# A change to a kernel

A Trainium2 kernel in raw Bass. Each change is traced through the code before it is run; then its result is given, and at the end why.

## The inputs

From the reference program:

~~~python
D_MODEL = 1024
BATCH = 1
SEQ = 256
DEPTH = 2
GRID_W = 64
CTX_LEN = 256
HEAD_DIM = 64
ROPE_THETA = 10000.0
NORM_EPS = 1e-6
Q_BLOCK = 128
NEG_INF = -1e30
ADA_CHUNKS = 6
NA_HEADS = 8
NA_WIN_H = 8
NA_WIN_W = 16
DIFF_HEADS = 4
DIFF_V_DIM = 2 * HEAD_DIM
GQA_Q_HEADS = 8
GQA_KV_HEADS = 2
GQA_GROUP = GQA_Q_HEADS // GQA_KV_HEADS
MLA_HEADS = 8
MLA_NOPE = 64
MLA_ROPE = 32
MLA_QK = MLA_NOPE + MLA_ROPE
MLA_V = 64
MLA_Q_RANK = 256
MLA_KV_RANK = 128
D_FF = 2816
N_EXPERTS = 8
TOP_K = 2
D_FF_EXPERT = 3584
MOE_BLOCK = 128
N_EVEN = (DEPTH + 1) // 2
N_ODD = DEPTH // 2
EVEN_COLS = (NA_HEADS * HEAD_DIM, NA_HEADS * HEAD_DIM, NA_HEADS * HEAD_DIM,
             DIFF_HEADS * 2 * HEAD_DIM, DIFF_HEADS * 2 * HEAD_DIM, DIFF_HEADS * DIFF_V_DIM)
ODD_COLS = (GQA_Q_HEADS * HEAD_DIM, GQA_KV_HEADS * HEAD_DIM, GQA_KV_HEADS * HEAD_DIM,
            MLA_Q_RANK, MLA_KV_RANK, MLA_ROPE)
EVEN_IN = sum(EVEN_COLS)
ODD_IN = sum(ODD_COLS)
~~~

The reference program's inputs, by name, type and shape:

~~~text
x: float32 [1, 256, 1024]
c: float32 [1, 1024]
ctx: float32 [1, 256, 1024]
c_ctx: float32 [1024]
ada_w: float32 [2, 1024, 6144]
ada_b: float32 [2, 6144]
norm1_g: float32 [2, 1024]
norm2_g: float32 [2, 1024]
ev_w_in: float32 [1, 1024, 3072]
ev_w_out: float32 [1, 1024, 1024]
na_q_g: float32 [1, 64]
na_k_g: float32 [1, 64]
na_rpb: float32 [1, 8, 15, 31]
diff_q_g: float32 [1, 64]
diff_k_g: float32 [1, 64]
diff_lq1: float32 [1, 64]
diff_lk1: float32 [1, 64]
diff_lq2: float32 [1, 64]
diff_lk2: float32 [1, 64]
diff_subln_g: float32 [1, 128]
ffn_w_gate: float32 [1, 1024, 2816]
ffn_w_up: float32 [1, 1024, 2816]
ffn_w_down: float32 [1, 2816, 1024]
od_w_in: float32 [1, 1024, 1184]
od_w_out: float32 [1, 1024, 1024]
gqa_q_g: float32 [1, 64]
gqa_k_g: float32 [1, 64]
mla_cq_g: float32 [1, 256]
mla_w_uq: float32 [1, 256, 768]
mla_ckv_g: float32 [1, 128]
mla_w_ukv: float32 [1, 128, 1024]
mla_q_g: float32 [1, 96]
mla_k_g: float32 [1, 96]
moe_router: float32 [1, 1024, 8]
moe_w1: float32 [1, 8, 1024, 3584]
moe_w3: float32 [1, 8, 1024, 3584]
moe_w2: float32 [1, 8, 3584, 1024]
~~~

## The kernel

This version passes the check below. Parts that the changes do not touch are left out, as marked.

~~~python
import math
from contextlib import ExitStack
import numpy as np
import concourse.bass as bass
from concourse import mybir
F32 = mybir.dt.float32
F32R = mybir.dt.float32r
I32 = mybir.dt.int32
ALU = mybir.AluOpType
ACT = mybir.ActivationFunctionType
AX = mybir.AxisListType
P = 128
D = 1024
KT = D // P
S_LAT = 256
S_ALL = 512
# ... lines 17 to 27 left out
NE = 8
# ... lines 29 to 55 left out
VEC_N = _o
# ... lines 57 to 96 left out
    def after(self, ins):
        ins.then_inc(self.sem, 1)
        self.n += 1
        self.eng.wait_ge(self.sem, self.n if self.reg is None else self.reg * self.per + self.n)
def build_kernel(nc, a, out):
    with ExitStack() as ctx:
        def sb(name, shape, dt=F32):
            return ctx.enter_context(nc.sbuf_tensor(name, shape, dt))
        def sem(name):
            return ctx.enter_context(nc.semaphore(name))
        xT = sb("xT", [P, KT, S_ALL])
        cst = sb("cst", [P, CST_N])
        vec = sb("vec", [P, VEC_N])
# ... lines 110 to 113 left out
        ng = sb("ng", [P, 2, 2, KT])
        ada = sb("ada", [P, 2, 48, 2])
        amod = sb("amod", [P, 2, 2, KT, 2])
# ... lines 117 to 128 left out
        rtr = sb("rtr", [P, KT, NE])
# ... lines 130 to 133 left out
        with ExitStack() as scope:
            bt = scope.enter_context(nc.sbuf_tensor("bt", [P, 8, 6, GRID_W], F32))
# ... lines 136 to 138 left out
        with ExitStack() as early:
# ... lines 140 to 142 left out
            scr = early.enter_context(nc.sbuf_tensor("scr", [P, 11, 512], F32))
        with ExitStack() as scope:
            ring3r = scope.enter_context(nc.sbuf_tensor("ring3_high", [P, SLOT], F32R))
            scope.enter_context(nc.sbuf_tensor("heads_kept", [P, 12288], F32))
            h0l = scope.enter_context(nc.sbuf_tensor("h0l", [P, KT, S_ALL], F32R))
            scope.enter_context(nc.sbuf_tensor("h0h_kept", [P, KT, S_ALL], F32))
            scope.enter_context(nc.sbuf_tensor("squares_kept", [P, 2, 512], F32))
            scr_hi = scope.enter_context(nc.sbuf_tensor("scr_high", [P, FU], F32R))
        with ExitStack() as dense:
            dense.enter_context(nc.sbuf_tensor("ring3_kept", [P, SLOT], F32))
# ... lines 153 to 155 left out
            hTh = dense.enter_context(nc.sbuf_tensor("hTh", [P, KT, S_ALL], F32R))
            dense.enter_context(nc.sbuf_tensor("scr_kept", [P, 6, 512], F32))
            fsb = dense.enter_context(nc.sbuf_tensor("fsb", [P, FU], F32R))
        assert 16384 == (KT + 2 * HALF_T[0]) * S_ALL
        with ExitStack() as scope:
            scope.enter_context(nc.sbuf_tensor("below_values", [P, SLOT + 8192], F32))
# ... lines 162 to 178 left out
        ps = [ctx.enter_context(nc.psum_tensor(f"ps{b}", [P, 512], F32)) for b in range(8)]
# ... lines 180 to 202 left out
        h0raw = area(8192, KT, S_ALL)
# ... lines 204 to 229 left out
        rt, rstd = scr[:, 4, :], scr[:, 5, :]
# ... lines 231 to 255 left out
        at = {nj: g for g, nj in enumerate(order)}
# ... lines 257 to 270 left out
        s_vec = sem("gains_and_router_loaded")
# ... lines 272 to 277 left out
        ada_tr = sem("modulation_rows_turned")
        ada_rd = sem("modulation_turns_taken")
        w_hi = sem("projection_weights_high_ready")
        w_lo = sem("projection_weights_low_ready")
        n00_low = sem("n00_low_parts_ready")
# ... lines 283 to 292 left out
        gain_rd = sem("gains_prepared")
        lam_in = sem("lambda_dots_ready")
        lam_ex = sem("lambda_exps_ready")
        norm = {}
        for nm in ("n00", "n01", "n10"):
            norm[nm] = {k: sem(f"{nm}_{k}") for k in ("square", "summed", "root", "scaled", "ready")}
# ... lines 299 to 303 left out
        for nm in ("L0", "L1"):
            proj[nm] = {k: sem(f"proj{nm}_{k}") for k in
# ... lines 306 to 308 left out
        for nm in ("A0", "A1"):
            att[nm] = {k: sem(f"att{nm}_{k}") for k in
# ... lines 311 to 313 left out
        for nm in ("O0", "O1"):
            outp[nm] = {k: sem(f"out{nm}_{k}") for k in ("done", "added")}
# ... lines 316 to 425 left out
        def piece(g, i):
            return rslot(g)[:, i * FU:(i + 1) * FU]
        def piece_hi(c, i):
            if c % 2 == 1:
                return ring3r[:, i * FU:(i + 1) * FU]
            return fsa[:, i, :] if i < 3 else scr_hi[:, :]
        def piece_lo(c, i):
            return ring012r[:, slot_of(at["W0", c]), i * FU:(i + 1) * FU]
# ... lines 434 to 470 left out
        for v, (c, t, hh) in enumerate(sequence):
            b = v % 4
            tb = tn[v % 3]
            ts = slice(t * P, (t + 1) * P)
# ... lines 475 to 541 left out
        for us in units.values():
# ... lines 543 to 551 left out
        def att_plan(layer):
            diffs, heads = [], []
            tiles = range(4) if layer == 0 else range(2)
            for t in tiles:
# ... lines 556 to 558 left out
                for p in range(4):
                    qs = slice(t * P, (t + 1) * P)
                    lo, hi = slice(0, 64), slice(64, 128)
                    if layer == 0:
# ... lines 563 to 566 left out
                        heads.append(dict(kind="head", t=t, nk=nk, col=p * P, last=(p == 3), half=0,
                                          q=[QT0[0][r, p, qs] for r in (lo, hi)],
                                          k=[QT0[1][r, p, k0:512] for r in (lo, hi)],
                                          bias=[bt[:, 2 * p + e, 2 - 2 * t:6 - 2 * t, :] if t < 2 else None
# ... lines 571 to 573 left out
                    else:
                        kv = p // 2
                        diffs.append(dict(kind="head", t=t, nk=nk, col=p * P, last=(p == 3), half=0,
                                          q=[QcT[r, p, qs] for r in (lo, hi)], k=[KcT[r, kv, :] for r in (lo, hi)],
                                          bias=[None, None],
# ... lines 579 to 619 left out
        def _(sp):
# ... lines 621 to 627 left out
            sp.dma_start(xT[:, :, 0:S_LAT], a["xT"].rearrange("(k p) n -> p k n", p=P)).then_inc(s_x, 16)
            sp.dma_start(xT[:, :, S_LAT:S_ALL], a["ctxT"].rearrange("(k p) n -> p k n", p=P)).then_inc(s_x, 16)
# ... lines 630 to 633 left out
            for g, (nm, j) in enumerate(order):
                if nm == "F0" and 2 <= j <= 4:
                    n0, n1 = ((0, 6), (6, 12), (12, NI))[j - 2]
                    sp.wait_ge(z_set, 1)
                    for z in range(2):
                        sp.dma_start(xs_rows[:, n0:n1, 512 * z:512 * z + 512],
                                     zeros.unsqueeze(1).to_broadcast([P, n1 - n0, 512])).then_inc(s_zero, 16)
                if (nm, j) == ("F0", 5):
                    for z in range(2):
                        sp.dma_start(ys[(NE - 1) * CAP:, :].rearrange("(n p) d -> p n d", p=P)[:, :, 512 * z:512 * z + 512],
                                     zeros.unsqueeze(1).to_broadcast([P, NE + 1, 512])).then_inc(s_zero, 16)
# ... lines 645 to 649 left out
                elif nm == "F0":
                    if j == 0:
                        sp.wait_ge(outp["O0"]["done"], 4)
                    load(g, slot3(g, 256)[:, 0:KT, :], cols(a["ffn_w_gate"], 256 * j, 256))
                    load(g, slot3(g, 256)[:, KT:2 * KT, :], cols(a["ffn_w_up"], 256 * j, 256), wait=False)
                elif nm == "D0":
                    r0 = (j // 4) * HALF_T[0] * P
                    rows = slice(r0, r0 + HALF_T[j // 4] * P)
# ... lines 658 to 701 left out
            for i in range(4):
                sp.wait_ge(m_add, 4 + i + 1)
                sp.dma_start(outk[:, 2 * i:2 * i + 2, :], xT[:, 2 * i:2 * i + 2, 0:S_LAT]).then_inc(s_out, 16)
            sp.wait_ge(s_out, 64)
        @block.gpsimd
        def _(pool):
# ... lines 708 to 714 stand in the diff
                    if not un["groups"]:
                        continue
                    if un.get("c") == "kv":
                        continue
                    pool.wait_ge(s["taken"], un["x"] + 1)
                    for gr in un["groups"]:
                        nh, hd = gr["nh"], gr["hd"]
                        gb = gr["gain"].unsqueeze(1).to_broadcast([P, nh, hd])
# ... lines 723 to 733 left out
                        pool.tensor_tensor(va, x, cos.unsqueeze(1).to_broadcast([P, nh, rl]), ALU.mult)
# ... lines 735 to 737 left out
                        for c in range(2):
                            for ax in range(2):
                                ins = pool.tensor_tensor(b4[:, :, ax, c, :], x4[:, :, ax, 1 - c, :],
                                                         s4[:, ax, c, :].unsqueeze(1).to_broadcast([P, nh, q]), ALU.mult)
# ... lines 742 to 762 left out
                        pool.wait_ge(s["rotary_ready"], rotary_of[t])
            def att_pool(nm):
                s, pl = att[nm], plans[nm]
                for jb in pl["pairs"]:
                    i = jb["pair"]
                    pool.wait_ge(s["inverse"], i + 1)
                    for e in range(2 if jb["kind"] == "head" else 1):
# ... lines 770 to 775 stand in the diff
            for rr in range(2):
                for h in range(8):
                    off = (h * RPB_DR + 1 - rr) * RPB_ROW + GRID_W - 1
                    pool.dma_start(bt[rr * 64:rr * 64 + 64, h, :, :],
                                   bass.AP(rp.tensor, off, [[2 * GRID_W - 2, 64], [RPB_ROW, 6], [1, 64]])).then_inc(s_bt, 16)
            att_pool("A0")
            pool.wait_ge(att["A0"]["turned"], plans["A0"]["banks"])
            pool.memset(zeros, 0.0).then_inc(z_set, 1)
            for f in range(FT):
# ... lines 785 to 787 left out
                pool.tensor_tensor(hidl[:, kept(f), :], hbuf[f % 2], hidh[:, kept(f), :].bitcast(F32), ALU.subtract)\
# ... lines 789 to 819 left out
        def _(act):
            ch = Chain(act, a_step)
            act.dma_start(adab[:, :, :].rearrange("p a b -> p (a b)"), a["adab"]).then_inc(s_cst, 16)
            act.dma_start(ng[:, :, :, :].rearrange("p a b c -> p (a b c)"), a["ng"]).then_inc(s_cst, 16)
# ... lines 824 to 827 left out
            def root(nm, nt, summed=1):
                s = norm[nm]
# ... lines 830 to 832 left out
            def proj_act(nm, between=lambda x: None):
                s = proj[nm]
                def squares(un):
                    v = un["v"]
                    act.wait_ge(s["done"], un["x"] + 1)
# ... lines 838 to 843 left out
                def root(un):
# ... lines 845 to 851 left out
                    for gr in un["groups"]:
                        ins = act.activation(rt8[:, v % 4, o:o + gr["nh"]], ss[:, v % 4, o:o + gr["nh"]], ACT.Sqrt,
                                             bias=eps[:, 0:1], scale=1.0 / gr["hd"])
# ... lines 855 to 867 left out
                us = units[nm]
                for x in range(len(us) + (3 if nm == "L0" else 1)):
# ... lines 870 to 877 left out
                    if late and nm == "L0":
                        store(us[x - 3])
                    between(x)
                return store
            def att_act(nm, between=lambda i: None):
                s, pl = att[nm], plans[nm]
                for i in range(NSTEP[nm]):
                    if nm == "A0" and i == ROOT_STEP:
                        act.wait_ge(s["ored"], 4)
                        act.activation(rt8[:, 0:2, :], ss[:, 0:2, :], ACT.Sqrt, bias=eps[:, 0:1], scale=1.0 / P)\
                           .then_inc(s["oroot"], 1)
                    jb = job_at(pl, i - LAG_TURN)
                    if jb is not None:
                        for e in range(2 if jb["kind"] == "head" else 1):
                            act.wait_ge(s["turned"], jb["banks0"] + e + 1)
                            if jb["kind"] == "sub":
                                act.activation(hTh[:, 4:8, jb["t"] * P:(jb["t"] + 1) * P],
                                               ps[4][:, :].rearrange("p (a b) -> p a b", b=P), ACT.Copy)\
# ... lines 896 to 900 left out
                            act.activation(probT[2 * (n % 2) + e][:, 0:jb["nk"]], ps[4 + e][:, 0:jb["nk"]], ACT.Copy)\
                               .then_inc(s["copied"], 1)
                    jb = job_at(pl, i)
                    if is_pair(jb):
                        n = jb["pair"]
                        for e in range(2):
# ... lines 907 to 910 left out
                            act.activation(prob[2 * (n % 3) + e][:, 0:jb["nk"]],
                                           ps[jb["sbank"] + e][:, 0:jb["nk"]], ACT.Exp, bias=nmx[:, c:c + 1], scale=1.0,
# ... lines 913 to 915 left out
                    if jb is not None and jb["last"]:
# ... lines 917 to 919 left out
                        if jb["kind"] == "diff":
                            act.activation(O0[:, t, 512:1024], bank[:, :], ACT.Copy)
# ... lines 922 to 924 left out
                        else:
                            act.activation((hTh if nm == "A0" else hT)[:, 4 * jb["half"]:4 * jb["half"] + 4, t * P:(t + 1) * P],
                                           bank[:, :].rearrange("p (a b) -> p a b", b=P), ACT.Copy).then_inc(s["out"], 1)
            act.wait_ge(s_x, 32)
            for k in range(KT):
                if k >= 4:
                    act.wait_ge(norm["n00"]["summed"], k - 3)
# ... lines 932 to 950 stand in the diff
                    act.wait_ge(slot_full[slot_of(g)], 16 * loads_upto(g))
# ... lines 952 to 961 stand in the diff
            def between(x):
                c = x // 4
                if x % 4 == 3 and c < 6:
                    act.wait_ge(ada_used, RING + c + 1)
                    act.wait_ge(ada_tr, RING + c)
                    act.activation(adar0, ps[6][:, :], ACT.Copy).then_inc(ada_row, 1)
                if x % 4 in (1, 2) and c < 5:
                    for i in (2 * (x % 4) - 2, 2 * (x % 4) - 1):
                        weights_hi(c + 1, i)
            proj_act("L0", between)
            def output_hi(h, i):
                if i == 0:
                    g = at["O0", h]
                    act.wait_ge(slot_full[slot_of(g)], 16 * loads_upto(g))
                act.activation(o_piece_hi(h, i), o_piece(h, i), ACT.Copy).then_inc(o_hi, 1)
# ... lines 977 to 982 left out
            def unit_high(u):
# ... lines 984 to 988 left out
                act.activation(unit_parts(u)[0], w, ACT.Copy).then_inc(f_hi, 1)
            for d in range(KT):
# ... lines 991 to 997 left out
                for c in range(2):
                    tc = slice(c * S_LAT, (c + 1) * S_LAT)
                    ins = act.activation(xa0[:, d, tc], xT[:, d, tc], ACT.Copy, scale=amod[:, 0, 1, d, c:c + 1])
                ins.then_inc(n_xa, 1)
            act.wait_ge(norm["n01"]["summed"], 1)
            act.activation(rt8[:, 0, 0:4], ps[6][:, 0:4], ACT.Sqrt, bias=eps[:, 0:1], scale=1.0 / D)\
               .then_inc(norm["n01"]["root"], 1)
            for k in range(KT):
                act.wait_ge(norm["n01"]["scaled"], k + 1)
                for c in range(2):
                    tc = slice(c * S_LAT, (c + 1) * S_LAT)
                    act.activation(hTh[:, k, tc], hraw[:, k, tc], ACT.Identity, bias=ada[:, 0, 24 + k, c:c + 1])\
                       .then_inc(norm["n01"]["ready"], 1)
            unit_high(4)
            for u in range(UF, NUF + UF + 1):
                if 5 <= u < NUF:
                    unit_high(u)
                if u - UF in up_at:
                    f = up_at[u - UF]
                    act.wait_ge(mul_rd, 2 + f + 1)
                    act.activation(hidh[:, kept(f), :], hbuf[f % 2], ACT.Copy).then_inc(f_hh, 1)
# ... lines 1019 to 1034 left out
            act.wait_ge(norm["n10"]["summed"], 1)
            act.activation(rt8[:, 0, 0:4], ps[6][:, 0:4], ACT.Sqrt, bias=eps[:, 0:1], scale=1.0 / D)\
               .then_inc(norm["n10"]["root"], 1)
            for c in range(2):
                for k in range(KT):
                    act.wait_ge(norm["n10"]["scaled"], KT * c + k + 1)
                    hv = hT[:, k, c * S_LAT:(c + 1) * S_LAT]
                    act.activation(hv, hv, ACT.Identity, bias=ada[:, 1, k, c:c + 1]).then_inc(norm["n10"]["ready"], 1)
            def between(x):
# ... lines 1044 to 1047 left out
                if i == 0:
                    act.activation(ro[:, 7, 1, :], ps[6][:, 0:NE], ACT.Copy).then_inc(sb_rd, 1)
                else:
                    act.activation(shift_b[:, (i - 1) * 512:i * 512], ps[8 - i][:, :], ACT.Copy).then_inc(sb_rd, 1)
# ... lines 1052 to 1056 left out
            def unit_hi(u, base):
# ... lines 1058 to 1061 left out
                act.activation(whi[:, u % URING, :], mslot[(u // 4) % MRING][:, (u % 4) * UNIT:(u % 4 + 1) * UNIT],
                               ACT.Copy).then_inc(m_hi, 1)
            for d in range(KT):
                act.wait_ge(outp["O1"]["added"], d + 1)
                act.activation(xa[:, d, :], xT[:, d, 0:S_LAT], ACT.Copy, scale=amod[:, 1, 1, d, 0:1]).then_inc(xa_rd, 1)
                if d == 3:
                    act.wait_ge(outp["O1"]["done"], 4)
# ... lines 1069 to 1084 left out
            def item_act(n, last):
                for h in range(NU):
# ... lines 1087 to 1097 left out
                    if last and h in (73, 74, 75, 76):
# ... lines 1099 to 1101 left out
                        act.activation(pick[c][t], pick[c][t], ACT.Copy, scale=R(1)[:, c, t:t + 1]).then_inc(c_scaled, 1)
# ... lines 1103 to 1108 left out
                act.activation(ytok[:, 0:512], ps[0][:, :], ACT.Copy).then_inc(m_ya, 1)
                if last:
                    act.wait_ge(m_pe, last_n * NU + NU)
                    act.activation(ytok[:, 512:1024], ps[1][:, :], ACT.Copy).then_inc(m_yb, 1)
# ... lines 1113 to 1119 left out
        def _(dve):
# ... lines 1121 to 1131 left out
            adam = ada[:, :, :, :].rearrange("p l m c -> p (l m) c")
            adabm = adab[:, :, :].rearrange("p l m -> p (l m)")
# ... lines 1134 to 1151 left out
            def acc_take(n):
# ... lines 1153 to 1155 left out
                dve.tensor_tensor(adam[:, ms, 0:nq], ps[6 + n % 2][:, 0:8].rearrange("p (m c) -> p m c", c=2)[:, :, 0:nq],
                                  adabm[:, ms].unsqueeze(2).to_broadcast([P, 4, nq]), ALU.add).then_inc(take_rd, 1)
            def ada_take(c):
                dve.wait_ge(ada_tr, RING + c + 1)
                ms = slice(16 + 4 * c, 20 + 4 * c)
                dve.tensor_tensor(adam[:, ms, :], ps[7][:, 0:8].rearrange("p (m c) -> p m c", c=2),
                                  adabm[:, ms].unsqueeze(2).to_broadcast([P, 4, 2]), ALU.add).then_inc(take_rd, 1)
            def mod(l, w, nc_=2):
                ch.after(dve.scalar_tensor_tensor(out=amod[:, l, w, :, 0:nc_], in0=ada[:, l, 24 * w + 8:24 * w + 16, 0:nc_],
                                                  scalar=1.0, in1=ng[:, w, l, :].unsqueeze(2).to_broadcast([P, KT, nc_]),
                                                  op0=ALU.add, op1=ALU.mult))
            def norm_recip(nm, nt):
                dve.wait_ge(norm[nm]["root"], 1)
                ch.after(dve.reciprocal(rstd[:, 0:nt], rt[:, 0:nt]))
            def proj_dve(nm, between=lambda x: None):
                s, us = proj[nm], units[nm]
                def take(x, un):
                    if un["copies"]:
                        if un["groups"]:
                            dve.wait_ge(s["squared"], un["v"] + 1)
                        else:
                            dve.wait_ge(s["done"], x + 1)
# ... lines 1178 to 1199 left out
                def second(un):
# ... lines 1201 to 1206 left out
                    if un.get("c") == "kv":
# ... lines 1208 to 1212 left out
                        dve.tensor_tensor(gr["dst"][:, :, MLA_NOPE:MLA_QK],
                                          krt[:, un["t"], :].unsqueeze(1).to_broadcast([P, 4, MLA_ROPE]),
                                          by_head.to_broadcast([P, 4, MLA_ROPE]), ALU.mult).then_inc(s["keys_scaled"], 1)
# ... lines 1216 to 1246 left out
            def att_dve(nm):
                s, pl = att[nm], plans[nm]
                for i in range(NSTEP[nm] + 1):
# ... lines 1250 to 1258 left out
                                ch.after(dve.tensor_tensor(b3, b3, jb["bias"][e], ALU.add))
# ... lines 1260 to 1262 left out
                    if jb is not None and jb["kind"] == "diff":
# ... lines 1264 to 1266 left out
                        dve.wait_ge(s["scaled"], jb["scales"])
# ... lines 1268 to 1279 left out
                    elif jb is not None:
# ... lines 1281 to 1283 left out
                        ch.after(dve.tensor_tensor(o3, o3, r4.unsqueeze(2).to_broadcast([P, 4, P]), ALU.mult))
                        dve.tensor_tensor(o3, o3, vv("diff_subln_g").unsqueeze(1).to_broadcast([P, 4, P]),
# ... lines 1286 to 1295 left out
                    if jb is not None and jb["kind"] == "sub":
                        ts = slice(jb["t"] * P, (jb["t"] + 1) * P)
                        dve.wait_ge(s["copied"], jb["banks"])
                        dve.tensor_tensor(outl[:, 4:8, ts], v3(ps[4][:, :], P), hTh[:, 4:8, ts].bitcast(F32), ALU.subtract)\
                           .then_inc(sub_lo, 1)
                    jb = job_at(pl, i - LAG_PV - 1)
                    if nm == "A0" and jb is not None and jb["last"] and jb["kind"] == "head":
                        ts = slice(jb["t"] * P, (jb["t"] + 1) * P)
                        dve.wait_ge(s["out"], jb["t"] + 1)
                        dve.tensor_tensor(outl[:, 0:4, ts], v3(ps[6 + jb["group"] % 2][:, :], P),
                                          hTh[:, 0:4, ts].bitcast(F32), ALU.subtract).then_inc(out_lo, 1)
# ... lines 1307 to 1310 left out
            def out_dve(nm, l, nc_, after, between=lambda d: None):
                s = outp[nm]
                nt = nc_ * S_LAT
                for d in range(KT):
                    dve.wait_ge(s["done"], d + 1)
                    for c in range(nc_):
                        tc = slice(c * S_LAT, (c + 1) * S_LAT)
                        ins = dve.scalar_tensor_tensor(out=xT[:, d, tc], in0=ps[d % 4][:, tc],
                                                       scalar=ada[:, l, 16 + d, c:c + 1], in1=xT[:, d, tc],
# ... lines 1320 to 1322 left out
                    x = xT[:, d, 0:nt]
                    ch.after(dve.tensor_tensor(sq[min(d, 1)][:, 0:nt], x, x, ALU.mult))
                    if d:
                        ins = dve.tensor_tensor(sq[0][:, 0:nt], sq[0][:, 0:nt], sq[1][:, 0:nt], ALU.add)
                        if d == KT - 1:
                            ins.then_inc(norm[after]["square"], 1)
                        else:
# ... lines 1330 to 1335 stand in the diff
            ch.after(dve.tensor_scalar(vv("mla_q_g"), vv("mla_q_g"), float(MLA_QK) ** -0.5, None, ALU.mult))
            dve.tensor_tensor(vv("mla_q_g")[:, 0:MLA_NOPE], vv("mla_q_g")[:, 0:MLA_NOPE], vv("mla_k_g")[:, 0:MLA_NOPE],
                              ALU.mult)
            dve.tensor_scalar(vv("diff_subln_g"), vv("diff_subln_g"), 1.0 - LAM_INIT, None, ALU.mult).then_inc(gain_rd, 1)
            dots = tn[2]
# ... lines 1341 to 1372 stand in the diff
                if x % 4 == 1 and c >= 1:
                    ada_take(c - 1)
                if x % 4 in (1, 2) and c < 5:
                    for i in (2 * (x % 4) - 2, 2 * (x % 4) - 1):
                        weights_lo(c + 1, i)
                if x == 22:
                    bias_dve()
# ... lines 1380 to 1382 left out
            mod(0, 1)
            att_dve("A0")
            def unit_low(u):
                hi, lo = unit_parts(u)
                dve.wait_ge(f_hi, u + 1)
                dve.tensor_tensor(lo, unit_src[u][1], hi.bitcast(F32), ALU.subtract).then_inc(f_lo, 1)
# ... lines 1389 to 1392 left out
            def modulate(v):
                n = chunk_at.get(v - v % 4)
                if v == first_unit("D0", 7):
# ... lines 1396 to 1398 left out
                    mod(1, 1, 1)
# ... lines 1400 to 1403 left out
                if v == first_unit("F0", 6):
                    dve.wait_ge(take_rd, 13)
                    mod(1, 0)
# ... lines 1407 to 1412 left out
            s, o = norm["n01"], outp["O0"]
            for d in range(KT):
                dve.wait_ge(o["done"], d + 1)
                for c in range(2):
                    tc = slice(c * S_LAT, (c + 1) * S_LAT)
                    ins = dve.scalar_tensor_tensor(out=xT[:, d, tc], in0=ps[d % 4][:, tc], scalar=ada[:, 0, 16 + d, c:c + 1],
                                                   in1=xT[:, d, tc], op0=ALU.mult, op1=ALU.add)
                ins.then_inc(o["added"], 1)
                dve.wait_ge(o["added"], d + 1)
                x = xT[:, d, :]
# ... lines 1423 to 1438 left out
            for k in range(KT + 1):
                if k < KT:
                    dve.wait_ge(n_xa, k + 1)
                    dve.tensor_tensor(hraw[:, k, :], xa0[:, k, :], ps[7][:, :], ALU.mult).then_inc(s["scaled"], 1)
                for c in range(2 if k else 0):
                    tc = slice(c * S_LAT, (c + 1) * S_LAT)
                    dve.wait_ge(s["ready"], 2 * (k - 1) + c + 1)
                    dve.scalar_tensor_tensor(out=hTl[:, k - 1, tc], in0=hraw[:, k - 1, tc],
                                             scalar=ada[:, 0, 24 + k - 1, c:c + 1], in1=hTh[:, k - 1, tc].bitcast(F32),
                                             op0=ALU.add, op1=ALU.subtract).then_inc(n01_low, 1)
# ... lines 1449 to 1490 left out
            for c in range(2):
                tc = slice(c * S_LAT, (c + 1) * S_LAT)
                for k in range(KT):
                    dve.wait_ge(n_xa, KT + k + 1)
                    dve.tensor_tensor(hT[:, k, tc], xa0[:, k, tc], ps[7][:, tc], ALU.mult).then_inc(s["scaled"], 1)
            proj_dve("L1")
            att_dve("A1")
            def unit_lo(u, base):
                dve.wait_ge(m_hi, u + 1 if base is None else base * NU + (u + 1))
                dve.tensor_tensor(wlo[:, u % URING, :], mslot[(u // 4) % MRING][:, (u % 4) * UNIT:(u % 4 + 1) * UNIT],
                                  whi[:, u % URING, :].bitcast(F32), ALU.subtract).then_inc(m_lo, 1)
            for d in range(KT):
                dve.wait_ge(outp["O1"]["done"], d + 1)
                dve.scalar_tensor_tensor(out=xT[:, d, 0:S_LAT], in0=ps[d % 2][:, 0:S_LAT], scalar=ada[:, 1, 16 + d, 0:1],
                                         in1=xT[:, d, 0:S_LAT], op0=ALU.mult, op1=ALU.add).then_inc(outp["O1"]["added"], 1)
# ... lines 1506 to 1536 left out
            dve.tensor_tensor(ro[:, 7, 0, 0:2], col[1], col[0], ALU.subtract).then_inc(rt_ein, 1)
# ... lines 1538 to 1565 left out
            def tokens_low(n):
                for hh in range(2):
                    dve.wait_ge(m_xh, hh + 1 if n is None else n * 2 + (hh + 1))
                    dve.tensor_tensor(xgr[:, 1, 4 * hh:4 * hh + 4, :], v3(ps[4 + hh][:, :], CAP),
                                      xgr[:, 0, 4 * hh:4 * hh + 4, :].bitcast(F32), ALU.subtract).then_inc(m_xl, 1)
            def last_choices():
# ... lines 1572 to 1578 left out
                dve.tensor_scalar(R(6)[:, :, 0], R(13)[:, :, NE - 1], thr, None, ALU.subtract).then_inc(bidx_rd, 1)
# ... lines 1580 to 1586 left out
            def item_dve(n, last):
                for h in range(NU):
# ... lines 1589 to 1596 left out
                    if h % 8 == 5 and 0 <= j < 7:
                        dve.wait_ge(m_hh, n * 7 + (j + 1))
                        hs = slice(QF * j, QF * j + QF)
                        dve.tensor_tensor(hidr[:, 1, hs, :], v3(ps[2 + j % 2][:, :], CAP),
                                          hidr[:, 0, hs, :].bitcast(F32), ALU.subtract).then_inc(m_hl, 1)
                    if h == 67 and not last:
                        tokens_low(n + 1)
                    if last and h == 67:
                        dve.wait_ge(m_pgt, 1)
                        dve.tensor_copy(pgT[:, :], ps[2][:, 0:S_LAT]).then_inc(m_pg, 1)
# ... lines 1607 to 1611 left out
            def add(bank, i):
                for q in range(2):
                    d = 2 * i + q
                    ins = dve.scalar_tensor_tensor(out=xT[:, d, 0:S_LAT], in0=ps[bank][:, q * S_LAT:(q + 1) * S_LAT],
                                                   scalar=ada[:, 1, 40 + d, 0:1], in1=xT[:, d, 0:S_LAT],
# ... lines 1617 to 1634 left out
        def _(pe):
            def arrived(g):
                pe.wait_ge(slot_full[slot_of(g)], 16 * loads_upto(g))
            def keep_busy(n, bank):
                for _ in range(n):
                    pe.matmul(ps[bank][:, :], fsa[:, 0, 0:P], fsa[:, 0, 0:512], start=True, stop=True)
            def norm_pe(nm, nth, bank, fill):
                s = norm[nm]
# ... lines 1643 to 1651 left out
                for t in range(4):
                    ins = pe.matmul(ps[7][:, t * P:(t + 1) * P], rs8[:, 0, t:t + 1].to_broadcast([P, P]), ident,
# ... lines 1654 to 1662 left out
                        ins = pe.matmul(bank[32 * q:32 * q + 32, :], scond[:, k, :], w[:, k, :],
                                        start=(r == 0), stop=(r == 1))
                ins.then_inc(ada_used, 1)
            def ada_turn(n, rows, c0):
                pe.wait_ge(ada_row, n + 1)
                for q in range(4):
# ... lines 1669 to 1677 stand in the diff
                        pe.wait_ge(s_cst, 48)
# ... lines 1679 to 1684 stand in the diff
                for m in range(4):
                    for q in range(nq):
                        c = 2 * m + q
                        ins = pe.matmul(ps[6 + n % 2][:, c:c + 1], acc[:, 2 * par + q, m * P:(m + 1) * P], ones[:, 0:1],
                                        start=True, stop=True)
                ins.then_inc(sum_rd, 1)
            def split3x(bank, xh, xl, wh, wl, first, last):
                pe.matmul(bank, xh, wh, start=first, stop=False)
                pe.matmul(bank, xh, wl, start=False, stop=False)
                return pe.matmul(bank, xl, wh, start=False, stop=last)
            def proj_pe(nm, between=lambda x: None):
                s, us = proj[nm], units[nm]
# ... lines 1697 to 1705 left out
                        w = src.shape[1]
                        ins = pe.transpose(ps[4 + v % 2][0:w, c * P:(c + 1) * P], src, ident)
                    ins.then_inc(s["turned"], 1)
                for x in range(len(us) + (LAGT if nm == "L0" else 0)):
                    if x < len(us):
                        un = us[x]
# ... lines 1712 to 1729 stand in the diff
                            if x == 0:
                                for k in range(KT):
                                    pe.wait_ge(norm["n10"]["ready"], k + 1)
                                    for q in us[0:2]:
                                        ins = pe.matmul(ps[q["bank"]][:, 0:q["width"]], q["lhs"][k], q["w"][k],
                                                        start=(k == 0), stop=(k == KT - 1))
                                        if k == KT - 1:
                                            ins.then_inc(s["done"], 1)
                            elif un["needs"]:
                                pe.wait_ge(s["stored"], un["needs"])
                            else:
                                pe.wait_ge(norm["n10"]["ready"], KT if un["t"] < 2 else 2 * KT)
                        if nm == "L1" and x >= 2:
# ... lines 1743 to 1745 left out
                            ins.then_inc(s["done"], 1)
                    if x >= LAGT and us[x - LAGT]["groups"]:
                        if nm == "L1":
                            between(x)
                        turn(us[x - LAGT])
# ... lines 1751 to 1753 left out
            def att_pe(nm, ahead=lambda i: None, between=lambda i: None):
                s, pl = att[nm], plans[nm]
                for i in range(NSTEP[nm]):
# ... lines 1757 to 1767 left out
                    if jb is not None:
# ... lines 1769 to 1771 left out
                        for e in range(2 if jb["kind"] == "head" else 1):
# ... lines 1773 to 1778 left out
                            else:
                                pe.wait_ge(s["scaled"], jb["scales"] - 1 + e)
# ... lines 1781 to 1808 left out
            def out0_tile(d, ks):
                h = d // 4
                for k in ks:
                    ws = slice(k % 2 * 512 + d % 4 * P, k % 2 * 512 + (d % 4 + 1) * P)
# ... lines 1813 to 1817 left out
                for k in ks:
                    ws = slice(k % 2 * 512 + d % 4 * P, k % 2 * 512 + (d % 4 + 1) * P)
                    ins = pe.matmul(ps[d % 4][:, :], o_piece_hi(h, k // 2)[:, ws], outl[:, k, :], start=False, stop=(k == 3))
                return ins
            def out_pe(nm, an, nt, nb, between=lambda d: None):
# ... lines 1823 to 1825 left out
                for d in range(KT):
# ... lines 1827 to 1835 left out
                    ins.then_inc(s["done"], 1)
                    between(d)
            pe.wait_ge(s_ones, 1)
            for k in range(KT):
                pe.wait_ge(norm["n00"]["square"], k + 1)
                pe.matmul(ps[6][:, :], ones[:, :], sq[k % 4], start=(k == 0), stop=(k == KT - 1))\
                  .then_inc(norm["n00"]["summed"], 1)
# ... lines 1843 to 1869 left out
            for d in range(KT):
# ... lines 1871 to 1875 left out
                out0_tile(d, range(4)).then_inc(outp["O0"]["done"], 1)
# ... lines 1877 to 1969 left out
            def router_tile(d):
                pe.wait_ge(xa_rd, d + 1)
                for t in range(2):
                    ts = slice(t * P, (t + 1) * P)
# ... lines 1974 to 2022 left out
            def item_pe(n, last):
                for h in range(NU):
# ... lines 2025 to 2029 left out
                    if c < 14:
# ... lines 2031 to 2034 left out
                        for k in range(2):
                            kk = 2 * part4 + k
                            ws = slice(k * 512, (k + 1) * 512)
# ... lines 2038 to 2041 left out
                    else:
# ... lines 2043 to 2046 left out
                        for z in range(2):
                            ws = slice(z * 512, z * 512 + 512)
# ... lines 2049 to 2105 left out
        "ng": tiles(np.stack([x["norm1_g"], x["norm2_g"]])).reshape(P, 32),
# ... lines 2107 to 2123 left out
~~~

## The check

Each version is built for the chip and then run in the instruction-level simulator with its race detector on. The run must end, and the outputs must be finite and agree with the reference within bounds. A version can fail by a data race, a semaphore race, a deadlock, NaN or inf, wrong values, a read of memory that it has not written, or a refusal by the build. The simulator fills memory that was never written with NaN and refuses most reads of bytes that still belong to an earlier tile. The race detector takes semaphore waits and drains, with what follows from them, as order. Queue order serves between TensorE's matmuls and transposes, except in the row-tile case below; on another engine it does not order a compute instruction's write after an earlier compute instruction's read, whatever the distance. It also counts as data races, when nothing orders them, two engines on one PSUM bank and 32-partition quadrant, reads included; two matmuls from different row tiles of one tiling mode into one bank and quadrant; and two Pool instructions in which different Q7 cores both read or both write the same 16 partitions, the cores being counted from each operand's start partition. A wait on an engine's compute instruction covers its earlier compute instructions. Most reads of SBUF or PSUM bytes last written under another tensor's name are refused, padding included.

## Change 1, to the kernel above

~~~diff
--- before.py
+++ after.py
@@ -708,7 +708,6 @@
             ch = Chain(pool, p_step)
             pool.memset(scond[:, :, :], 0.0).then_inc(s_czero, 1)
             pool.memset(ones[:, :], 1.0).then_inc(s_ones, 1)
-            pool.wait_ge(gain_rd, 1)
             def rotate(nm):
                 s = proj[nm]
                 for un in units[nm]:
@@ -770,6 +769,13 @@
                         c = (2 * i + e) % 64
                         pr = prob[2 * (i % 3) + e][:, 0:jb["nk"]]
                         pool.tensor_scalar(pr, pr, rsum[:, c:c + 1], 1.0, ALU.mult, ALU.mult).then_inc(s["scaled"], 1)
+            pool.wait_ge(ada_rd, 2)
+            for c in range(2):
+                for k in range(KT):
+                    tc = slice(c * S_LAT, (c + 1) * S_LAT)
+                    pool.tensor_scalar(h0raw[:, k, tc], h0raw[:, k, tc], amod[:, 0, 0, k, c:c + 1], ada[:, 0, k, c:c + 1],
+                                       ALU.mult, ALU.add).then_inc(norm["n00"]["scaled"], 1)
+            pool.wait_ge(gain_rd, 1)
             rotate("L0")
             rp = a["rpb"]
             pool.wait_ge(proj["L0"]["done"], 20)
@@ -932,19 +938,17 @@
                 act.activation(sq[k % 4], xT[:, k, :], ACT.Square).then_inc(norm["n00"]["square"], 1)
             act.wait_ge(eps_set, 1)
             root("n00", S_ALL, KT)
-            act.dma_start(vec[:, :], a["vec"].partition_broadcast(P)).then_inc(s_vec, 16)
-            act.dma_start(rtr[:, :, :], a["moe_router"].rearrange("(k p) n -> p k n", p=P)).then_inc(s_vec, 16)
             for j in range(4):
                 act.wait_ge(ada_used, j + 1)
                 if j >= 2:
                     act.wait_ge(ada_tr, j - 1)
                 act.activation(adar[j % 2], ps[j % 2][:, :], ACT.Copy).then_inc(ada_row, 1)
-            def tokens_hi(c):
-                for k in range(KT):
-                    tc = slice(c * S_LAT, (c + 1) * S_LAT)
-                    act.wait_ge(norm["n00"]["scaled"], KT * c + k + 1)
-                    act.activation(hTh[:, k, tc], h0raw[:, k, tc], ACT.Identity, bias=ada[:, 0, k, c:c + 1])\
-                       .then_inc(norm["n00"]["ready"], 1)
+            act.dma_start(vec[:, :], a["vec"].partition_broadcast(P)).then_inc(s_vec, 16)
+            act.dma_start(rtr[:, :, :], a["moe_router"].rearrange("(k p) n -> p k n", p=P)).then_inc(s_vec, 16)
+            def tokens_hi(c, k):
+                tc = slice(c * S_LAT, (c + 1) * S_LAT)
+                act.wait_ge(norm["n00"]["scaled"], KT * c + k + 1)
+                act.activation(hTh[:, k, tc], h0raw[:, k, tc], ACT.Copy).then_inc(norm["n00"]["ready"], 1)
             def weights_hi(c, i):
                 g = at["W0", c]
                 if i == 0:
@@ -952,10 +956,12 @@
                 if c >= 2:
                     act.wait_ge(proj["L0"]["done"], 4 * (c - 2) + 4)
                 act.activation(piece_hi(c, i), piece(g, i), ACT.Copy).then_inc(w_hi, 1)
-            tokens_hi(0)
-            for i in range(4):
-                weights_hi(0, i)
-            tokens_hi(1)
+            for k in range(KT):
+                if k % 2 == 0:
+                    weights_hi(0, k // 2)
+                tokens_hi(0, k)
+            for k in range(KT):
+                tokens_hi(1, k)
             act.wait_ge(lam_in, 1)
             act.activation(lamt[:, 2:4], lamt[:, 0:2], ACT.Exp).then_inc(lam_ex, 1)
             act.wait_ge(gain_rd, 1)
@@ -1330,6 +1336,31 @@
                             ch.after(ins)
                     between(d)
             norm_recip("n00", S_ALL)
+            for k in range(KT):
+                ins = dve.tensor_tensor(h0raw[:, k, :], xT[:, k, :], rstd[:, 0:S_ALL], ALU.mult)
+            ch.after(ins)
+            dve.wait_ge(ada_tr, 4)
+            dve.tensor_tensor(adam[:, 0:16, :], ps[7][:, 0:32].rearrange("p (m c) -> p m c", c=2),
+                              adabm[:, 0:16].unsqueeze(2).to_broadcast([P, 16, 2]), ALU.add).then_inc(ada_rd, 1)
+            dve.wait_ge(ada_rd, 1)
+            dve.scalar_tensor_tensor(out=amod[:, 0, 0, :, :], in0=ada[:, 0, 8:16, :], scalar=1.0,
+                                     in1=ng[:, 0, 0, :].unsqueeze(2).to_broadcast([P, KT, 2]),
+                                     op0=ALU.add, op1=ALU.mult).then_inc(ada_rd, 1)
+            def tokens_lo(c, k):
+                tc = slice(c * S_LAT, (c + 1) * S_LAT)
+                dve.wait_ge(norm["n00"]["ready"], KT * c + k + 1)
+                dve.tensor_tensor(h0l[:, k, tc], h0raw[:, k, tc], hTh[:, k, tc].bitcast(F32), ALU.subtract)\
+                   .then_inc(n00_low, 1)
+            def weights_lo(c, i):
+                dve.wait_ge(w_hi, 4 * c + i + 1)
+                dve.tensor_tensor(piece_lo(c, i), piece(at["W0", c], i), piece_hi(c, i).bitcast(F32), ALU.subtract)\
+                   .then_inc(w_lo, 1)
+            for k in range(KT):
+                if k % 2 == 0:
+                    weights_lo(0, k // 2)
+                tokens_lo(0, k)
+            for k in range(KT):
+                tokens_lo(1, k)
             dve.wait_ge(s_vec, 32)
             for n in ("na_q_g", "diff_q_g", "gqa_q_g"):
                 dve.tensor_scalar(vv(n), vv(n), HD ** -0.5, None, ALU.mult)
@@ -1341,32 +1372,6 @@
             ch.after(dve.tensor_tensor(dots[:, 0:64], vv("diff_lq1"), vv("diff_lk1"), ALU.mult))
             ch.after(dve.tensor_tensor(dots[:, 64:128], vv("diff_lq2"), vv("diff_lk2"), ALU.mult))
             dve.tensor_reduce(lamt[:, 0:2], v3(dots[:, 0:128], 64), AX.X, ALU.add).then_inc(lam_in, 1)
-            dve.wait_ge(ada_tr, 4)
-            dve.tensor_tensor(adam[:, 0:16, :], ps[7][:, 0:32].rearrange("p (m c) -> p m c", c=2),
-                              adabm[:, 0:16].unsqueeze(2).to_broadcast([P, 16, 2]), ALU.add).then_inc(ada_rd, 1)
-            dve.wait_ge(ada_rd, 1)
-            mod(0, 0)
-            def tokens_lo(c):
-                tc = slice(c * S_LAT, (c + 1) * S_LAT)
-                for k in range(KT + 2):
-                    if k < KT:
-                        dve.scalar_tensor_tensor(out=h0raw[:, k, tc], in0=xT[:, k, tc], scalar=amod[:, 0, 0, k, c:c + 1],
-                                                 in1=rstd[:, tc], op0=ALU.mult, op1=ALU.mult)\
-                            .then_inc(norm["n00"]["scaled"], 1)
-                    if k >= 2:
-                        dve.wait_ge(norm["n00"]["ready"], KT * c + k - 1)
-                        dve.scalar_tensor_tensor(out=h0l[:, k - 2, tc], in0=h0raw[:, k - 2, tc],
-                                                 scalar=ada[:, 0, k - 2, c:c + 1],
-                                                 in1=hTh[:, k - 2, tc].bitcast(F32), op0=ALU.add, op1=ALU.subtract)\
-                            .then_inc(n00_low, 1)
-            def weights_lo(c, i):
-                dve.wait_ge(w_hi, 4 * c + i + 1)
-                dve.tensor_tensor(piece_lo(c, i), piece(at["W0", c], i), piece_hi(c, i).bitcast(F32), ALU.subtract)\
-                   .then_inc(w_lo, 1)
-            tokens_lo(0)
-            for i in range(4):
-                weights_lo(0, i)
-            tokens_lo(1)
             lam_dve()
             def between(x):
                 c = x // 4
@@ -1669,9 +1674,13 @@
                     c = c0 + 2 * q
                     ins = pe.matmul(ps[7][:, c:c + 2], rows[:, q * P:(q + 1) * P], cv("groups"), start=True, stop=True)
                 ins.then_inc(ada_tr, 1)
+            def busy_tokens(n):
+                for _ in range(n):
+                    pe.matmul(ps[5][:, :], xT[:, 0, 0:P], xT[:, 0, :], start=True, stop=True)
             def ada_first():
                 for j in range(4):
                     if j >= 2:
+                        busy_tokens((4, 3)[j - 2])
                         pe.wait_ge(ada_row, j - 1)
                     ada_chunk(at["A0a", j], ps[j % 2])
                     if j == 0:
@@ -1679,6 +1688,7 @@
                     else:
                         ada_turn(j - 1, adar[(j - 1) % 2], 8 * (j - 1))
                 ada_turn(3, adar[1], 24)
+                busy_tokens(3)
             def ada_sum(n, nq, i=None):
                 par = n % 2
                 pe.wait_ge(acc_rd, n + 1 if i is None else i * 2 + (n + 1))
@@ -1712,18 +1722,20 @@
                         if x >= 4:
                             pe.wait_ge(s["taken"], x - 3)
                         if nm == "L0":
-                            c, ts = un["chunk"], slice(un["t"] * P, (un["t"] + 1) * P)
-                            if x == 2:
-                                pe.wait_ge(n00_low, 2 * KT)
-                            for k in range(KT):
-                                if x == 0:
-                                    pe.wait_ge(n00_low, k + 1)
+                            c, side = un["chunk"], us[x:x + 1] if x >= 4 else us[x:x + 2] if x % 2 == 0 else []
+                            for k in range(KT if side else 0):
+                                if x < 4:
+                                    pe.wait_ge(n00_low, KT * (x // 2) + k + 1)
                                 if un["t"] == 0 and k % 2 == 0:
                                     pe.wait_ge(w_lo, 4 * c + k // 2 + 1)
                                 ws = slice(k % 2 * 512, k % 2 * 512 + 512)
-                                ins = split3x(ps[un["bank"]][:, :], hTh[:, k, ts], h0l[:, k, ts],
-                                              piece_hi(c, k // 2)[:, ws], piece_lo(c, k // 2)[:, ws], k == 0, k == KT - 1)
-                            ins.then_inc(s["done"], 1)
+                                for q in side:
+                                    ts = slice(q["t"] * P, (q["t"] + 1) * P)
+                                    ins = split3x(ps[q["bank"]][:, :], hTh[:, k, ts], h0l[:, k, ts],
+                                                  piece_hi(c, k // 2)[:, ws], piece_lo(c, k // 2)[:, ws],
+                                                  k == 0, k == KT - 1)
+                                    if k == KT - 1:
+                                        ins.then_inc(s["done"], 1)
                         elif all(q["g"] != un["g"] for q in us[:x]):
                             arrived(un["g"])
                         if nm == "L1":
~~~

### Trace

**Step 1. The hunks, in order.**
- Pool top: `pool.wait_ge(gain_rd, 1)` leaves the start.
- Pool before `rotate("L0")`: wait `ada_rd` 2, sixteen in-place `tensor_scalar` on `h0raw` with `amod` and `ada` pointers, each incrementing `n00` "scaled"; then the `gain_rd` wait.
- ACT: the `vec` and `rtr` DMAs move behind the `adar` loop; `tokens_hi(c, k)` becomes a plain Copy of `h0raw` into `hTh`.
- ACT: `weights_hi(0, k // 2)` is interleaved with `tokens_hi(0, k)`.
- DVE: after `norm_recip`, eight multiplies into `h0raw`, the `ps[7]` take into `ada`, the `amod` computation, then interleaved `weights_lo` and `tokens_lo`; all now precede `s_vec`.
- DVE: the old block is removed, `mod(0, 0)` included.
- PE: `busy_tokens` writes `ps[5]` from `xT`, called 4, 3 and 3 times.
- PE `proj_pe` L0: units 0 and 1, then 2 and 3, are computed in pairs.

**Step 2. Is the arithmetic the same?** Before: `xT * amod * rstd`, then plus `ada` in ACT (bias) and in DVE (in0 add). Now DVE forms `xT * rstd` for all 512 columns, and Pool does `ALU.mult` by `amod[:, 0, 0, k, c]` and `ALU.add` of `ada[:, 0, k, c]`. ACT copies the sum to F32R and DVE subtracts: high plus low equals the sum. The inlined `amod` line matches `mod` at l=0, w=0: `ada[:, 0, 8:16, :]`, plus 1.0, times `ng[:, 0, 0, :]`. Only rounding differs.

**Step 3. Does Pool see finished data?** Pool waits `ada_rd` 2. The first increment is on the `adam[:, 0:16, :]` add. DVE waits for it, then issues the `amod` instruction, which gives the second. `h0raw` k=0..7 came earlier on DVE, with `ch.after(ins)` on k=7. A wait on an engine's compute instruction covers its earlier compute instructions, so `h0raw`, `ada` and `amod` are all ordered. The operands are all SBUF and F32, legal for GpSimd; the tile starts at partition 0 in each, so every Q7 core keeps its own partitions. The sixteen slices are disjoint, so no Pool instruction touches another's bytes.

**Step 4. DVE's earlier reads.** `rstd` is written by `norm_recip` through `ch.after`, so the multiplies are ordered behind it. `xT`: ACT waited `s_x` 32, its squares led to `summed`, then `root`, and DVE waited `root`. `adab` and `ng` were formerly read after `s_vec`; is their arrival still covered? DVE waits `ada_tr` 4; PE issues its turns only after `pe.wait_ge(s_cst, 48)` in the j=0 branch. The waiting value is a multiple of 16 and the two printed ACT loads contribute to it. The turns also need that wait for `cv("groups")`. The chain holds without `s_vec`. `ps[7]` has been finished by PE at that count, and the next PE code printed writes `ps[5]`.

**Step 5. Scaled and ready counts.** Pool increments c outer, k inner: 1..8 for c=0, 9..16 for c=1. ACT waits `KT * c + k + 1`: 1 at first, 8 at (0,7), 16 at the end. `ready` follows in the same order, and `tokens_lo` waits the same numbers. DVE reads `h0raw` written by Pool: Pool, scaled, ACT, ready, DVE. No later writer of `h0raw` stands between.

**Step 6. Can the interleave lock?** ACT order: w_hi 1, ready 1, ready 2, w_hi 2, ready 3, up to w_hi 4, ready 7, ready 8, then ready 9..16. DVE waits w_hi 1, ready 1, ready 2, w_hi 2, the same order. ACT waits nothing from DVE there except through Pool's `ada_rd`, met earlier. `weights_hi(0, i)` needs only the weight slot. `ada_tr` 4 needs `ada_row` 4, which ACT gives before either DMA. DVE reaches `s_vec` 32 after its tokens; the DMAs were issued before ACT's first token. Then `gain_rd`, `lam_in`; ACT waits `lam_in`, gives `lam_ex`, then waits `gain_rd`. Pool waits `gain_rd` only after its sixteen increments, so that wait holds nothing back. No cycle.

**Step 7. What did the removed order protect?** ACT now writes `piece_hi(0, 0)`, that is `fsa[:, 0, :]`, before any `scaled` wait, so possibly while PE runs `ada_turn(3, adar[1], 24)`. Does `adar[1]` share bytes with `fsa`? The placement of `adar` and `fsa` is left out. `adar0` lives through L0 beside a live `fsa`, so it is elsewhere; for `adar[1]` no printed line decides. `scr_hi` can be placed: behind `squares_kept`, so it is rows 2 and 3 of `scr`, used as squares. It is written at i=3, k=6, after `tokens_hi(0, 5)` and after `root` waited for all sums; `rt` and `rstd` are rows 4 and 5. That one is clear.

**Step 8. DVE write after its own read.** `dots = tn[2]` is now written after `h0raw` is consumed. Between stands `ch.after(dve.tensor_scalar(vv("mla_q_g") ...))`, a DVE self-wait after the last `tokens_lo`; it covers those reads even if the bytes overlapped. Stores of L0 units depend on later DVE work, hence also on it. Pool's last write of `h0raw` precedes scaled 16, ready 16, and that self-wait.

**Step 9. `busy_tokens`.** It reads `xT[:, 0, 0:P]` and `xT[:, 0, :]`: 128 stationary, 512 moving columns, one bank out. The printed PE stream has the `square` waits first, which imply `s_x` 32; the `ada_first` call stands in left-out lines after them. The next `ps[5]` users are the turns on `ps[4 + v % 2]`, also TensorE, ordered by queue, and nothing reads the bank between. DVE's later write to `xT` follows `O0` done, after these matmuls.

**Step 10. Pairing in `proj_pe`.** x=0: side is units 0 and 1; k=0 waits `n00_low` 1 and `w_lo` 1; k=2 waits 3 and `w_lo` 2; k=7 waits 8. Tokens 0..255 are t=0,1, matching c=0. The low waits cover `hTh` too, since `tokens_lo` read it after ready. x=1: side empty, no matmul. x=2: waits 9..16 for t=2,3. x=3 empty. x=4 onward: single unit, `taken` x-3, `w_lo` at t=0. `done` rises unit 0 then unit 1, once each, so counts are kept. The two open groups need different banks; the `taken` x-3 rule shows four rotating banks. `ps[0]` and `ps[1]` were read by ACT before `ada_row` 4, which PE waited for in its last turn. A turn at x at least `LAGT` may need results from Pool, DVE and ACT, which need no `done` that is not already given.

**Step 11. Weighing.** Every printed chain closes. The riskiest new access is Pool's in-place update of `h0raw`, closed by `pool.wait_ge(ada_rd, 2)` on one side and the `scaled` wait on the other. What stays open is the earlier write of `fsa` against unseen placement of `adar[1]`, where a data race would appear. The forecast is a pass.

Verdict before the run: it passes the check (chance of passing: 84 in 100).

### Result

The version passed the check. It also gave the right result on a Trainium2 chip.

## Why change 1 passed

A near version deadlocked:

~~~text
DeadlockException: Deadlock detected!
simulate(): machine quiescent with 29 timeline(s) still parked — deadlock:
  core 0 I-1076: parked on SemWait { wait: SyncWait { sync_type: semaphore, id: 136, ant_name: Some("n00_scaled"), wait_mode: sem_ge_imm, wait_value: Some(1), wait_reg: None }, receive_overhead_ns: 8 }
  core 0 I-3283: parked on SemWait { wait: SyncWait { sync_type: semaphore, id: 137, ant_name: Some("n00_ready"), wait_mode: sem_ge_imm, wait_value: Some(1), wait_reg: None }, receive_overhead_ns: 7 }
[cut]
~~~

From that version to this one:

~~~diff
--- before.py
+++ after.py
@@ -709,5 +709,4 @@
             pool.memset(scond[:, :, :], 0.0).then_inc(s_czero, 1)
             pool.memset(ones[:, :], 1.0).then_inc(s_ones, 1)
-            pool.wait_ge(gain_rd, 1)
             def rotate(nm):
                 s = proj[nm]
@@ -777,4 +776,5 @@
                     pool.tensor_scalar(h0raw[:, k, tc], h0raw[:, k, tc], amod[:, 0, 0, k, c:c + 1], ada[:, 0, k, c:c + 1],
                                        ALU.mult, ALU.add).then_inc(norm["n00"]["scaled"], 1)
+            pool.wait_ge(gain_rd, 1)
             rotate("L0")
             rp = a["rpb"]
~~~

The easiest place to break is Pool's start. `gain_rd` is incremented by DVE only after its token loops, and each `tokens_lo` first waits `dve.wait_ge(norm["n00"]["ready"], KT * c + k + 1)`. ACT gives `ready` after waiting `scaled`, and Pool now gives `scaled`. So Pool must not wait `gain_rd` before its sixteen `tensor_scalar` instructions. Here `pool.wait_ge(gain_rd, 1)` stands after that loop and before `rotate("L0")`. The loop itself waits only `ada_rd` 2, both of whose increments DVE gives before any token wait.

The near version kept the wait right after `pool.memset(ones[:, :], 1.0)`. Its message shows waits on `n00_scaled` at 1 and `n00_ready` at 1, the first token in each case. By the code these are ACT's wait in `tokens_hi` and DVE's in `tokens_lo`. Pool's park on `gain_rd` is likely among the cut lines. In the kernel before the change the early wait was harmless, because DVE itself incremented `scaled` and gave `gain_rd` before the tokens. The deciding rule comes from the code: an engine's stream stops at a wait, so an increment behind it cannot help meet it. The message confirms two links of the cycle.

The trace in hindsight. Step 6 decided it: "Pool waits `gain_rd` only after its sixteen increments" is the very placement that separates the two versions. It closed that risk in one sentence without following the cycle that the early wait would make. No step's argument is false, but step 1 is loosely worded: `busy_tokens` is called three times, and the calls issue 4, 3 and 3 matmuls. Recounted, `scaled` and `ready` reach 16, and the low waits run 1 to 8 at x=0 and 9 to 16 at x=2.

Step 7's rows of `scr`, and step 10's four rotating banks, rest on left-out definitions; the place of the `ada_first` call in step 9 does too. The pass, in the simulator and with a right result on the chip, shows that the doubt over `adar[1]` and `fsa` brought no failure. The placement itself stays unprinted.

To carry over. When production of a value moves to another engine, list every wait already ahead of the new increment on that engine, and check that none needs an event that the value's own consumers give only after using it.
